# A change to a kernel

A Trainium2 kernel in Tile. Each change is traced through the code before it is run; then its result is given, and at the end why.

## The inputs

From the reference program:

~~~python
D_MODEL = 2048
BATCH = 1
SEQ = 256
DEPTH = 1
D_SSM = 1024
SSM_GROUP = 16
N_SSM_GROUPS = D_SSM // SSM_GROUP
SSM_STATE = 64
DT_MIN = 1e-3
DT_MAX = 1e-1
N_HEADS = 8
HEAD_DIM = 128
D_ATT = N_HEADS * HEAD_DIM
Q_BLOCK = 128
N_BRANCHES = 2
D_IN_PROJ = D_SSM + 3 * D_ATT + N_BRANCHES * D_MODEL
N_EXPERT_GROUPS = 4
EXPERTS_PER_GROUP = 8
N_EXPERTS = N_EXPERT_GROUPS * EXPERTS_PER_GROUP
TOP_K_IN_GROUP = 2
D_FF_EXPERT = 512
EPS = 1e-6
kernel_name = "hybrid_s5_stickbreaking_hmoe_block"
~~~

The reference program's inputs, by name, type and shape:

~~~text
x: float32 [1, 256, 2048]
attn_norm_g: float32 [1, 2048]
w_in: float32 [1, 2048, 8192]
lambda_re: float32 [1, 64, 64]
lambda_im: float32 [1, 64, 64]
log_dt: float32 [1, 64]
ssm_b_re: float32 [1, 64, 64, 16]
ssm_b_im: float32 [1, 64, 64, 16]
ssm_c_re: float32 [1, 64, 16, 64]
ssm_c_im: float32 [1, 64, 16, 64]
ssm_d: float32 [1, 1024]
w_glu: float32 [1, 1024, 1024]
q_norm_g: float32 [1, 128]
k_norm_g: float32 [1, 128]
w_branch_ssm: float32 [1, 1024, 2048]
w_branch_att: float32 [1, 1024, 2048]
w_out: float32 [1, 2048, 2048]
ffn_norm_g: float32 [1, 2048]
router_group_w: float32 [1, 2048, 4]
router_group_b: float32 [1, 4]
router_expert_w: float32 [1, 2048, 32]
router_expert_b: float32 [1, 32]
expert_w_gate: float32 [1, 32, 2048, 512]
expert_w_up: float32 [1, 32, 2048, 512]
expert_w_down: float32 [1, 32, 512, 2048]
~~~

## The kernel

This version passes the check below. Parts that the changes do not touch are left out, as marked.

~~~python
import math
from contextlib import ExitStack
import concourse.bass as bass
import concourse.tile as tile
from concourse import mybir
from concourse._compat import with_exitstack
from concourse.masks import make_identity
F32 = mybir.dt.float32
F32R = mybir.dt.float32r
I32 = mybir.dt.int32
AF = mybir.ActivationFunctionType
OP = mybir.AluOpType
AX = mybir.AxisListType
PSUM = bass.MemoryType.PSUM
P = 128
T = 256
D = 2048
EPS = 1e-6
NE = 32
CAP = 32
BIG = 1.0e4
NEG = -1.0e30
MAGIC = 12582912.0
class Meter:
    def __init__(self, eng, load, key):
        self.eng, self.load, self.key = eng, load, key
# ... lines 27 to 54 left out
def hybrid_block(ctx, tc, A, out):
    nc = tc.nc
    load = {"vec": 0.0, "act": 0.0, "pe": 0.0}
    vec = Meter(nc.vector, load, "vec")
# ... lines 59 to 61 left out
    U = [ctx.enter_context(tc.tile_pool(name=f"u{i}", bufs=1)) for i in range(10)]
    def unit(i, shape, dt, name):
        return U[i].tile(shape, dt, name=name, tag="u")
    def slot(h, shape, dt, name):
        return U[6].tile(shape, dt, name=name, tag=f"h{h}")
    cp = ctx.enter_context(tc.tile_pool(name="cp", bufs=1))
    wctx = ExitStack()
    wp = wctx.enter_context(tc.tile_pool(name="wp", bufs=3))
    pacc = ctx.enter_context(tc.tile_pool(name="pacc", bufs=4, space=PSUM))
    pbg = ctx.enter_context(tc.tile_pool(name="pbg", bufs=2, space=PSUM))
    ctx.enter_context(tc.manual_schedule())
    def acc_tile(name="acc"):
        return pacc.tile([P, 512], F32, name=name, tag="acc")
    def bg_tile(k):
        return pbg.tile([P, 512], F32, name="bg" + "ab"[k], tag="bg" + "ab"[k])
    blocks = []
    def add_block(src, nk, begin, mm, fin):
        blocks.append((src, nk, begin, mm, fin))
    subs = []
    raw_t, hl_t = {}, {}
    def dma(i):
        if i >= len(subs):
            return
        src, s = subs[i][:2]
        raw_t[i] = wp.tile([P, 2, 512], F32, name="raw", tag="raw")
        sp.dma_start(raw_t[i], src[:, 2 * s:2 * s + 2, :])
    def split(i):
        if i >= len(subs):
            return
        raw = raw_t.pop(i)
        h = wp.tile([P, 2, 512], F32R, name="wh", tag="wh")
        l = wp.tile([P, 2, 512], F32R, name="wl", tag="wl")
        act.copy(h, raw)
        vec.tensor_tensor(l, raw, h, op=OP.subtract)
        hl_t[i] = (h, l)
    xh = unit(0, [P, 16, T], F32R, "xh")
    xl = unit(1, [P, 16, T], F32R, "xl")
    xT = unit(4, [P, 16, T], F32, "xT")
    g1 = cp.tile([P, 16], F32, name="g1")
    small = cp.tile([P, 3, 32], F32, name="lamdt")
    dsk = cp.tile([P, 8], F32, name="dsk")
    qkg = cp.tile([P, 2], F32, name="qkg")
    g2 = cp.tile([P, 16], F32, name="g2")
    wrg = cp.tile([P, 16, 36], F32, name="wrg")
    rbias = cp.tile([P, 36], F32, name="rbias")
    ident = cp.tile([P, P], F32, name="ident")
    make_identity(nc, ident)
    ones = cp.tile([P, P], F32, name="ones")
    pool.memset(ones, 1.0)
    uge = cp.tile([P, P], F32, name="uge")
    pool.affine_select(out=uge, in_=ones, pattern=[[-1, P]], compare_op=OP.is_ge, fill=0.0,
                       base=0, channel_multiplier=1)
    ult = cp.tile([P, P], F32, name="ult")
    pool.affine_select(out=ult, in_=ones, pattern=[[1, P]], compare_op=OP.is_gt, fill=0.0,
                       base=0, channel_multiplier=-1)
    nmask = cp.tile([P, P], F32, name="nmask")
    pool.memset(nmask, 0.0)
    pool.affine_select(out=nmask, in_=nmask, pattern=[[1, P]], compare_op=OP.is_gt, fill=NEG,
                       base=0, channel_multiplier=-1)
    iota = cp.tile([P, 32], F32, name="iota")
    pool.iota(iota, pattern=[[1, 32]], base=0, channel_multiplier=0, allow_small_or_imprecise_dtypes=True)
    iotan = cp.tile([P, 32], F32, name="iotan")
    vec.tensor_scalar(iotan, iota, -BIG, None, op0=OP.add)
    desc = cp.tile([P, 8], F32, name="desc")
    vec.tensor_scalar(desc, iota[:, 0:8], -1.0, 8.0, op0=OP.mult, op1=OP.add)
    def rsqrt(y, v, t):
        act.activation(t, v, AF.Sqrt)
        vec.reciprocal(y, t)
        vec.tensor_tensor(t, y, y, op=OP.mult)
        vec.tensor_tensor(t, t, v, op=OP.mult)
        vec.tensor_scalar(t, t, -0.5, 1.5, op0=OP.mult, op1=OP.add)
        vec.tensor_tensor(y, y, t, op=OP.mult)
    rstd = cp.tile([P, 2], F32, name="rstd")
    rstdB = cp.tile([P, T], F32, name="rstdB")
    uy = unit(2, [P, 2, 8, T], F32, "uy")
    uT, yT = uy[:, 0], uy[:, 1]
    prog = {"step": 0}
    def b_orient(src, nk, lh, ll, fin, flag=None):
        st = {}
        def begin():
            if flag:
                need(flag)
            st["a"] = [acc_tile() for _ in range(2)]
        def mm(s, h, l):
            for kk in range(2):
                k = 2 * s + kk
                for t in range(2):
                    a = st["a"][t]
                    tt = slice(t * P, t * P + P)
                    pe.matmul(a, lh(k)[:, tt], h[:, kk], start=(k == 0), stop=False)
                    pe.matmul(a, lh(k)[:, tt], l[:, kk], start=False, stop=False)
                    pe.matmul(a, ll(k)[:, tt], h[:, kk], start=False, stop=(k == nk - 1))
        add_block(src, nk, begin, mm, lambda: fin(st["a"]))
    def a_orient(src, nk, rh, rl, fin, banks, flag=None):
        st = {}
        def begin():
            if flag:
                need(flag)
            st["a"] = banks()
        def mm(s, h, l):
            for kk in range(2):
                k = 2 * s + kk
                for m in range(4):
                    a = st["a"][m][:, 0:T]
                    mc = slice(m * P, m * P + P)
                    pe.matmul(a, h[:, kk, mc], rh(k), start=(k == 0), stop=False)
                    pe.matmul(a, h[:, kk, mc], rl(k), start=False, stop=False)
                    pe.matmul(a, l[:, kk, mc], rh(k), start=False, stop=(k == nk - 1))
        add_block(src, nk, begin, mm, lambda: fin(st["a"]))
    acc4 = lambda: [acc_tile() for _ in range(4)]
    bg4 = lambda: [bg_tile(0), bg_tile(0), bg_tile(1), bg_tile(1)]
    def u_fin(n):
        def f(a):
            for m in range(4):
                vec.tensor_tensor(uT[:, 4 * n + m, :], a[m][:, 0:T], rstdB, op=OP.mult)
            if n == 1:
                prog["u"] = True
        return f
    for n in range(2):
        a_orient(A["win"][n], 16, lambda k: xh[:, k], lambda k: xl[:, k], u_fin(n), bg4 if n == 0 else acc4)
    S = {}
    def qkv_fin(which, half):
        def f(a):
            if which == 0 and half == 0:
                S["vq"] = unit(9, [P, 4, 1024], F32, "vq")
                S["qk"] = unit(3, [P, 2, 2, 1024], F32, "qk")
            if which == 2 and half == 0:
                S["v"] = S["vq"][:, 0:2]
            for t in range(2):
                dst = (S["v"][:, t] if which == 2 else S["qk"][:, which, t])[:, 512 * half:512 * half + 512]
                act.activation(dst, a[t], AF.Copy, scale=rstd[:, t:t + 1])
            prog[("qkv", which, half)] = True
        return f
# ... lines 195 to 197 left out
    def gate_fin(which, n):
        def f(a):
            if n == 0:
                need("qkT" if which == 1 else "att")
                S["gate", which] = unit(3 if which == 1 else 4, [P, 2, D], F32, f"gate{which}")
            for t in range(2):
                act.activation(S["gate", which][:, t, 512 * n:512 * n + 512], a[t], AF.Sigmoid,
                               scale=rstd[:, t:t + 1])
        return f
    for n in range(4):
        b_orient(A["win"][12 + n], 16, lambda k: xh[:, k], lambda k: xl[:, k], gate_fin(1, n))
    YA = {}
    def att_fin(n):
        def f(a):
            c = slice(512 * n, 512 * n + 512)
            for t in range(2):
                g = S["gate", 1][:, t, c]
                vec.tensor_tensor(g, a[t], g, op=OP.mult)
        return f
# ... lines 217 to 220 left out
    def glu_fin(n):
        def f(a):
            if n == 0:
                ys = unit(7, [P, 2, 8, T], F32R, "ys")
                S["ys"] = (ys[:, 0], ys[:, 1])
            for m in range(4):
                b = 4 * n + m
                act.activation(uT[:, b], a[m][:, 0:T], AF.Sigmoid)
                vec.tensor_tensor(uT[:, b], uT[:, b], yT[:, b], op=OP.mult)
                act.copy(S["ys"][0][:, b], uT[:, b])
                vec.tensor_tensor(S["ys"][1][:, b], uT[:, b], S["ys"][0][:, b], op=OP.subtract)
        return f
# ... lines 233 to 235 left out
        def f(a):
            c = slice(512 * n, 512 * n + 512)
            if n == 0:
                S["mh"] = unit(0, [P, 16, T], F32R, "mh")
                S["ml"] = unit(1, [P, 16, T], F32R, "ml")
            for t in range(2):
                g = S["gate", 0][:, t, c]
                m = S["gate", 1][:, t, c]
                vec.tensor_tensor(g, a[t], g, op=OP.mult)
                vec.tensor_tensor(m, m, g, op=OP.add)
            for t in range(2):
                later(1, lambda t=t: merge_tr(n, t))
        return f
    def merge_tr(n, t):
        ps = bg_tile(t)
        for i in range(4):
            k = 4 * n + i
            pe.transpose(ps[:, P * i:P * i + P], S["gate", 1][:, t, P * k:P * k + P], ident)
        tt = slice(P * t, P * t + P)
        pv = ps.rearrange("p (i c) -> p i c", i=4)
        act.copy(S["mh"][:, 4 * n:4 * n + 4, tt], pv)
        vec.tensor_tensor(S["ml"][:, 4 * n:4 * n + 4, tt], pv, S["mh"][:, 4 * n:4 * n + 4, tt], op=OP.subtract)
    for n in range(4):
        b_orient(A["wbs"][n], 8, lambda k: S["ys"][0][:, k], lambda k: S["ys"][1][:, k], ssm_fin(n))
    ssq = cp.tile([P, 2, 4], F32, name="ssq")
    def out_fin(n):
        def f(a):
            c = slice(512 * n, 512 * n + 512)
            x2 = S["x2"]
            if n == 0:
                xt2 = unit(2, [P, 4, 4, T], F32, "xt2")
                S["xt2"] = [xt2[:, i] for i in range(4)]
                S["lg"] = [bg_tile(1), bg_tile(1)]
            for t in range(2):
                vec.tensor_tensor(x2[:, t, c], x2[:, t, c], a[t], op=OP.add)
            for t in range(2):
                later(1, lambda t=t: x2_tr(n, t))
            for t in range(2):
                later(2, lambda t=t: route_mm(n, t))
        return f
    def x2_tr(n, t):
        ps = bg_tile(0)
        for i in range(4):
            k = 4 * n + i
            pe.transpose(ps[:, P * i:P * i + P], S["x2"][:, t, P * k:P * k + P], ident)
        act.copy(S["xt2"][n][:, :, P * t:P * t + P], ps.rearrange("p (i c) -> p i c", i=4))
        junk = slot(n, [P, 512], F32, "junk")
        act.activation(junk, S["x2"][:, t, 512 * n:512 * n + 512], AF.Square, accum_out=ssq[:, t, n:n + 1])
    def route_mm(n, t):
        for i in range(4):
            k = 4 * n + i
            pe.matmul(S["lg"][t][:, 0:36], S["xt2"][n][:, i, P * t:P * t + P], wrg[:, k], start=(k == 0), stop=(k == 15))
    for n in range(4):
        b_orient(A["wout"][n], 16, lambda k: S["mh"][:, k], lambda k: S["ml"][:, k], out_fin(n))
    for bi, (src, nk, begin, mm, fin) in enumerate(blocks):
        for s in range(nk // 2):
            subs.append((src, s, nk, begin, mm, fin))
    def x_prep(c):
        ks = slice(4 * c, 4 * c + 4)
        for k in range(4 * c, 4 * c + 4):
            vec.tensor_scalar(xT[:, k], xT[:, k], g1[:, k:k + 1], None, op0=OP.mult)
        act.copy(xh[:, ks], xT[:, ks])
        vec.tensor_tensor(xl[:, ks], xT[:, ks], xh[:, ks], op=OP.subtract)
# ... lines 299 to 311 left out
    BC = unit(8, [P, 8, 32, 16], F32, "BC")
    xtok = unit(3, [P, 2, D], F32, "xtok")
    def side_loads():
        pool.dma_start(BC[:, 0:4], A["bc"])
        pool.dma_start(dsk, A["ssm_d"])
        pool.dma_start(qkg, A["qkg"])
        pool.dma_start(g2, A["g2"])
        pool.dma_start(wrg, A["wr"])
        pool.dma_start(rbias, A["rb"])
        prog["side"] = True
    rtmp = cp.tile([P, 3, 2], F32, name="rtmp")
    def init_stats():
        pool.dma_start(small, A["lamdt"])
        pool.dma_start(xtok[:, 0], A["x"][0])
        yield 0
        yield 0
        pool.dma_start(xtok[:, 1], A["x"][1])
        yield 0
        yield 0
        side_loads()
        yield 0
        for t in range(2):
            act.activation(xtok[:, t], xtok[:, t], AF.Square, accum_out=rtmp[:, 0, t:t + 1])
        vec.tensor_scalar(rtmp[:, 1], rtmp[:, 0], 1.0 / D, EPS, op0=OP.mult, op1=OP.add)
        rsqrt(rstd, rtmp[:, 1], rtmp[:, 2])
        yield 2.0
        ps = acc_tile()
        for t in range(2):
            pe.transpose(ps[:, P * t:P * t + P], rstd[:, t:t + 1].to_broadcast([P, P]), ident)
        vec.tensor_copy(rstdB, ps[:, 0:T])
        prog["rsb"] = True
        yield 0.5
        vec.tensor_tensor(wrg, wrg, g2[:, :, None].to_broadcast([P, 16, 36]), op=OP.mult)
        vec.tensor_scalar(qkg[:, 0:1], qkg[:, 0:1], float(P) ** -0.5, None, op0=OP.mult)
        yield 0.8
    coef = [cp.tile([P, 2, 2, 16], F32, name=f"coef{h}") for h in range(2)]
    prod = [cp.tile([P, 2, 2, 16], F32, name=f"prod{h}") for h in range(2)]
    def scan(Vs):
        at = [1, 1]
        while ("V", 0) not in prog:
            yield 0
        yield -1
        while min(at) < P:
            on = [h for h in range(2) if ("V", h) in prog and at[h] < P]
            for h in on:
                X, c = Vs[h], at[h]
                vec.tensor_tensor(prod[h], X[:, c - 1][:, :, None, :].to_broadcast([P, 2, 2, 16]), coef[h], op=OP.mult)
            for k in range(2):
                for h in on:
                    X, c = Vs[h], at[h]
                    vec.tensor_tensor(X[:, c], X[:, c], prod[h][:, k], op=OP.add)
            for h in on:
                at[h] += 1
            if len(on) == 1:
                load["vec"] += 0.4
            yield 1 if on else 0
        prog["scan"] = True
    def ssm():
        sm = unit(7, [P, 40, 32], F32, "sm")
        smi = cp.tile([P, 32], I32, name="smi")
        cnt = [0]
        def new():
            cnt[0] += 1
            return sm[:, cnt[0] - 1]
        def tt(o, a, b, op):
            vec.tensor_tensor(o, a, b, op=op)
            return o
        def mul(a, b, o=None):
            return tt(new() if o is None else o, a, b, OP.mult)
# ... lines 381 to 406 left out
        act.activation(sh, r, AF.Sin, scale=0.5)
# ... lines 408 to 423 left out
        vec.tensor_scalar(a2i, a2i, 2.0, None, op0=OP.mult)
# ... lines 425 to 431 left out
        def bc(a):
            return a[:, :, None].to_broadcast([P, 32, 16])
        bre, bim, t1, t2 = (BC[:, 4 + i] for i in range(4))
        BBD = unit(9, [P, 4, 32, 32], F32, "BBD")
        CBD = unit(5, [P, 4, 32, 32], F32, "CBD")
        pool.memset(BBD.rearrange("p a b c -> p (a b c)"), 0.0)
        pool.memset(CBD.rearrange("p a b c -> p (a b c)"), 0.0)
        def diag(X, s, g):
            return X[64 * g:64 * g + 64, s, :, 16 * g:16 * g + 16]
        def part(a, g):
            return a[64 * g:64 * g + 64]
        while "side" not in prog:
            yield 0
        Br, Bi, Cr, Ci = (BC[:, i] for i in range(4))
# ... lines 446 to 472 left out
        for g in range(2):
            vec.scalar_tensor_tensor(diag(CBD, 3, g), part(t1, g), -1.0, part(t2, g), op0=OP.mult, op1=OP.subtract)
        yield 2.4
        yield 0
        BT = unit(4, [P, 8, 4, P], F32, "BT")
        for b in range(8):
            ps = bg_tile(1)
            for s in range(4):
                pe.transpose(ps[:, P * s:P * s + P], BBD[:, s, 4 * b:4 * b + 4, :].rearrange("p a c -> p (a c)"), ident)
            act.copy(BT[:, b], ps.rearrange("p (s c) -> p s c", s=4))
            yield 0.7
        CB = cp.tile([P, 8, 32], F32, name="CB")
        ps = bg_tile(1)
        for b in range(8):
            for j in range(4):
                for s in range(2):
                    pe.matmul(ps[32 * j:32 * j + 32, 32 * b:32 * b + 32], BBD[:, s, 4 * b + j], CBD[:, s, 4 * b + j],
                              start=(s == 0), stop=(s == 1), tile_position=(0, 32 * j))
            if b % 4 == 3:
                yield 1.0
        act.copy(CB, ps[:, 0:T].rearrange("p (b c) -> p b c", b=8))
        while "u" not in prog:
            yield 0
        yield 0
        Vs = [unit(7 + h, [P, P, 2, 16], F32, f"Vs{h}") for h in range(2)]
        gens.append(scan(Vs))
        for b in range(8):
            tiles = [bg_tile(0), bg_tile(0), bg_tile(1), bg_tile(1)]
            for ri in range(2):
                for (s, par) in ((2 + ri, 0), (ri, 1)):
                    for j in range(4):
                        js = slice(32 * j, 32 * j + 32)
                        pe.matmul(tiles[j][:, P * ri:P * ri + P], BT[js, b, s], uT[js, b, par::2],
                                  start=(par == 0), stop=(par == 1), tile_position=(32 * j, 0))
            for j in range(4):
                src = tiles[j][:, 0:T].rearrange("p (r c) -> p c r", r=2)
                dst = Vs[b // 4][:, :, :, 4 * (b % 4) + j]
                act.copy(dst, src)
            if b % 4 == 3:
                prog["V", b // 4] = True
            yield 0
        while "scan" not in prog:
            yield 0
        yield 0
        for b in range(8):
            ps = bg_tile(0)
            X = Vs[b // 4]
            for par in (1, 0):
                for si in range(3 if par == 0 else 2):
                    for j in range(4):
                        js = slice(32 * j, 32 * j + 32)
                        i = 4 * (b % 4) + j
                        if par == 1:
                            pe.matmul(ps[js, P:2 * P], CBD[:, si, 4 * b + j], X[:, :, si, i],
                                      start=(si == 0), stop=(si == 1), tile_position=(0, 32 * j))
                        elif si == 0:
                            pe.matmul(ps[js, 0:P], CB[js, b], uT[js, b, 0::2], start=True, stop=False,
                                      tile_position=(32 * j, 32 * j))
                        else:
                            pe.matmul(ps[js, 1:P], CBD[:, 1 + si, 4 * b + j], X[:, 0:P - 1, si - 1, i],
                                      start=False, stop=(si == 2), tile_position=(0, 32 * j))
            pt = lambda a: a.rearrange("p (c t) -> p t c", t=2)
            vec.scalar_tensor_tensor(pt(yT[:, b]), pt(uT[:, b]), dsk[:, b:b + 1],
                                     ps[:, 0:T].rearrange("p (t c) -> p t c", t=2), op0=OP.mult, op1=OP.add)
            yield 0.4
        prog["y"] = True
        zz = unit(5, [P, 2, 8, T], F32R, "zz")
        S["z"] = (zz[:, 0], zz[:, 1])
        c0 = math.sqrt(2.0 / math.pi) * 0.044715
# ... lines 542 to 552 left out
    hst = cp.tile([P, 3, 2, 2, 8], F32, name="hst")
    def attention():
# ... lines 555 to 574 left out
        QT = [slot(h, [P, 2, T], F32, f"qkT{h}") for h in range(8)]
# ... lines 576 to 586 left out
        AT = unit(4, [P, 2, 2, 2, 3, P], F32, "AT")
        gens.insert(0, heads(QT, AT[:, 0], (0, 2)))
        gens.insert(1, heads(QT, AT[:, 1], (4, 6)))
    def heads(QT, at, firsts):
        while ("qkv", 2, 1) not in prog:
            yield 0
        if firsts[0]:
            yield -3
        v = S["v"]
        z, e = at[:, 0], at[:, 1]
        zf, ef = (a.rearrange("p i a b -> p i (a b)") for a in (z, e))
        for h0 in firsts:
            for i in range(2):
                h = h0 + i
                ps = bg_tile(1)
                pe.matmul(ps[:, 0:T], QT[h][:, 1, 0:P], QT[h][:, 0], start=True, stop=True)
                pe.matmul(ps[:, T:T + P], QT[h][:, 1, P:T], QT[h][:, 0, P:T], start=True, stop=True)
                act.copy(zf[:, i, P:T], ps[:, P:T])
                vec.tensor_tensor(z[:, i, 0:3:2], ps[:, 0:384].rearrange("p (a b) -> p a b", a=3)[:, 0:3:2],
                                  nmask[:, None, :].to_broadcast([P, 2, P]), op=OP.add)
                yield 0
            act.activation(ef, zf, AF.Abs)
            act.activation(ef, ef, AF.Exp, scale=-1.0)
            act.activation(ef, ef, AF.Ln, bias=1.0)
            yield -2
            vec.scalar_tensor_tensor(ef, zf, 0.0, ef, op0=OP.max, op1=OP.add)
            yield 0
            for i in range(2):
                ps = bg_tile(0)
                pe.matmul(ps[:, 0:T], uge, ef[:, i, 0:T], start=True, stop=False)
                pe.matmul(ps[:, P:T], ones, ef[:, i, T:384], start=False, stop=True)
                pe.matmul(ps[:, T:384], uge, ef[:, i, T:384], start=True, stop=True)
                vec.tensor_tensor(zf[:, i], zf[:, i], ps[:, 0:384], op=OP.subtract)
                yield 0
            act.activation(ef, zf, AF.Exp)
            yield -2
            ps = bg_tile(1)
            for i in range(2):
                vs = slice(P * (h0 + i), P * (h0 + i) + P)
                pe.matmul(ps[:, T * i:T * i + T], v[:, 0, vs], ef[:, i, 0:T], start=True, stop=False)
                pe.matmul(ps[:, T * i + P:T * i + T], v[:, 1, vs], ef[:, i, T:384], start=False, stop=True)
            for i in range(2):
                y = slot(h0 + i, [P, 2, T], F32R, f"ya{h0 + i}")
                act.copy(y[:, 0], ps[:, T * i:T * i + T])
                vec.tensor_tensor(y[:, 1], ps[:, T * i:T * i + T], y[:, 0], op=OP.subtract)
                YA[h0 + i] = (y[:, 0], y[:, 1])
            yield 0
        if len(YA) == 8:
            prog["att"] = True
    ring = [U[i] for i in (8, 5, 7, 4, 3, 1)]
    pieces = [(e, i) for e in range(NE) for i in range(6)]
    ptile = {}
    nextp = [0]
    def load_piece():
        n = nextp[0]
        if n >= len(pieces):
            return
        e, i = pieces[n]
        tl = ring[n % len(ring)].tile([P, 4, 1024], F32, name="ew", tag="u")
        if i < 4:
            sp.dma_start(tl, A["wgu"][e][:, 4 * i:4 * i + 4, :])
        else:
            sp.dma_start(tl, A["wd"][e][:, 4 * (i - 4):4 * (i - 4) + 4, :])
        ptile[e, i] = tl
        nextp[0] += 1
    gens = [init_stats(), attention(), ssm()]
    pend = []
    def later(d, f):
        pend.append((prog["step"] + d, f))
    def run_pend():
        k = 0
        while k < len(pend):
            if pend[k][0] <= prog["step"]:
                pend.pop(k)[1]()
            else:
                k += 1
    def need(flag):
        while flag not in prog:
            assert gens
            for g in list(gens):
                if next(g, None) is None:
                    gens.remove(g)
    SLACK = 2.0
# ... lines 670 to 673 left out
    for i in range(nsub):
        prog["step"] = i
        src, s, nk, begin, mm, fin = subs[i]
        if i == 7:
            need("rsb")
        if i in (1, 3, 5):
            x_prep((i + 1) // 2)
        split(i + 2)
# ... lines 682 to 711 left out
    wctx.close()
    rt = ctx.enter_context(tc.tile_pool(name="rt", bufs=1, reuse_waits="tile"))
    w2 = ctx.enter_context(tc.tile_pool(name="w2", bufs=1, reuse_waits="tile"))
    ring.append(w2)
    r2 = cp.tile([P, 4, 2], F32, name="r2")
    vec.tensor_reduce(r2[:, 0], ssq, axis=AX.X, op=OP.add)
    vec.tensor_scalar(r2[:, 1], r2[:, 0], 1.0 / D, EPS, op0=OP.mult, op1=OP.add)
    rsqrt(r2[:, 2], r2[:, 1], r2[:, 3])
    rs2 = r2[:, 2]
    lg = rt.tile([P, 2, 36], F32, name="lgs")
    for t in range(2):
        vec.scalar_tensor_tensor(lg[:, t], S["lg"][t][:, 0:36], rs2[:, t:t + 1], rbias, op0=OP.mult, op1=OP.add)
    R1 = rt.tile([P, 12, 2], F32, name="R1")
    R4 = rt.tile([P, 3, 2, 4], F32, name="R4")
    R8 = rt.tile([P, 6, 2, 8], F32, name="R8")
    R32 = rt.tile([P, 5, 2, 4, 8], F32, name="R32")
    def bcl(a, n):
        return a[:, :, None].to_broadcast([P, 2, n])
    def first_max(oh, x, m, tmp, one, n):
        vec.tensor_reduce(m, x, axis=AX.X, op=OP.max)
        vec.tensor_tensor(tmp, x, bcl(m, n), op=OP.is_equal)
        vec.tensor_tensor(tmp, tmp, desc[:, None, 8 - n:8].to_broadcast([P, 2, n]), op=OP.mult)
        vec.tensor_reduce(one, tmp, axis=AX.X, op=OP.max)
        vec.tensor_tensor(oh, tmp, bcl(one, n), op=OP.is_equal)
# ... lines 736 to 747 left out
    vec.scalar_tensor_tensor(el, oh1, NEG, el, op0=OP.mult, op1=OP.add)
# ... lines 749 to 753 left out
    M = R32[:, 1].rearrange("p t g e -> p t (g e)")
# ... lines 755 to 771 left out
    G = R32[:, 2].rearrange("p t g e -> p t (g e)")
# ... lines 773 to 776 left out
    vec.scalar_tensor_tensor(Go, rank, float(CAP), G, op0=OP.is_ge, op1=OP.mult)
    OV = rt.tile([P, 3, 32], F32, name="OV")
# ... lines 779 to 785 left out
    ovn = rt.tile([P, 1], F32, name="ovn")
    vec.tensor_copy(ovn, OV[:, 1, 31:32])
    vec.tensor_tensor(OV[:, 1], OV[:, 1], OV[:, 0], op=OP.mult)
    OL = rt.tile([1, 32, 32], F32, name="OL")
    one_row = lambda a: a[0:1, None, :].to_broadcast([1, 32, 32])
    io1 = rt.tile([1, 32], F32, name="io1")
    vec.tensor_scalar(io1, iota[0:1], 1.0, None, op0=OP.add)
    vec.tensor_tensor(OL, one_row(OV[:, 1]), io1[:, :, None].to_broadcast([1, 32, 32]), op=OP.is_equal)
    vec.tensor_tensor(OL, OL, one_row(iota), op=OP.mult)
    olf = rt.tile([1, 33], F32, name="olf")
    vec.tensor_reduce(olf[:, 1:33], OL, axis=AX.X, op=OP.add)
    vec.tensor_copy(olf[:, 0:1], ovn[0:1])
    oli = rt.tile([1, 33], I32, name="oli")
    vec.tensor_copy(oli, olf)
    accv = unit(0, [P, 2, D], F32, "accv")
    XB = unit(2, [P, 2, 16, P], F32, "XB")
    XE = [None, None]
    SC = [None, None]
    def gather(q):
        EQ = slot(0, [P, 2, 4, 32], F32, "EQ")
        SL = slot(1, [P, 2, P], F32, "SL")
        es = slice(4 * q, 4 * q + 4)
        vec.tensor_tensor(EQ, slotv[:, :, es][:, :, :, None].to_broadcast([P, 2, 4, 32]),
                          iotan[:, None, None, :].to_broadcast([P, 2, 4, 32]), op=OP.is_equal)
        EQf = EQ.rearrange("p t e c -> p t (e c)")
        for t in range(2):
            vec.tensor_scalar(SL[:, t], EQf[:, t], rs2[:, t:t + 1], None, op0=OP.mult)
        vec.tensor_tensor(EQ, EQ, G[:, :, es][:, :, :, None].to_broadcast([P, 2, 4, 32]), op=OP.mult)
        X = XB[:, q % 2]
        for k4 in range(4):
            ps = bg_tile(0)
            for i in range(4):
                k = 4 * k4 + i
                for t in range(2):
                    pe.matmul(ps[:, P * i:P * i + P], x2[:, t, P * k:P * k + P], SL[:, t], start=(t == 0), stop=(t == 1))
            vec.tensor_tensor(X[:, 4 * k4:4 * k4 + 4], ps.rearrange("p (i c) -> p i c", i=4),
                              g2[:, 4 * k4:4 * k4 + 4, None].to_broadcast([P, 4, P]), op=OP.mult)
        ps = bg_tile(1)
        for t in range(2):
            pe.transpose(ps[:, P * t:P * t + P], EQf[:, t], ident)
        sc = slot(2 + q % 2, [P, T], F32, "sc")
        act.copy(sc, ps[:, 0:T])
        XE[q % 2], SC[q % 2] = X, sc
    Y4 = [None]
    def expert(e):
        q, i = divmod(e, 4)
        X = XE[q % 2]
        gu = acc_tile()
        for k in range(16):
            w = ptile[e, k // 4]
            for j in range(4):
                pe.matmul(gu[32 * j:32 * j + 32, 0:T], X[:, k, 32 * i:32 * i + 32], w[:, k % 4, T * j:T * j + T],
                          start=(k == 0), stop=(k == 15), tile_position=(0, 32 * j))
            if k % 4 == 3:
                load_piece()
        sg = slot(4 + e % 2, [P, P], F32, "sg")
        act.activation(sg, gu[:, 0:P], AF.Silu)
        vec.tensor_tensor(sg, sg, gu[:, P:T], op=OP.mult)
        ht = bg_tile(1)
        pe.transpose(ht[:, 0:P], sg, ident)
        hT = slot(6 + e % 2, [P, P], F32, "hT")
        act.copy(hT, ht[:, 0:P])
        dn = acc_tile()
        for j in range(4):
            w = ptile[e, 4 + j // 2].rearrange("p a b -> p (a b)").rearrange("p (j c) -> p j c", j=2)
            for c in range(4):
                pe.matmul(dn[32 * c:32 * c + 32, :], hT[:, 32 * j:32 * j + 32], w[:, j % 2, 512 * c:512 * c + 512],
                          start=(j == 0), stop=(j == 3), tile_position=(0, 32 * c))
            if j % 2 == 1:
                load_piece()
        if i == 0:
            Y4[0] = rt.tile([P, D], F32, name="Y4")
        for c in range(4):
            dst, srcp = Y4[0][32 * i:32 * i + 32, 512 * c:512 * c + 512], dn[32 * c:32 * c + 32, :]
            if c % 2:
                vec.tensor_copy(dst, srcp)
            else:
                act.copy(dst, srcp)
    def scatter(q):
        for t in range(2):
            for n in range(4):
                ps = acc_tile()
                pe.matmul(ps, SC[q % 2][:, P * t:P * t + P], Y4[0][:, 512 * n:512 * n + 512], start=True, stop=True)
                c = slice(512 * n, 512 * n + 512)
                vec.tensor_tensor(accv[:, t, c], (x2 if q == 0 else accv)[:, t, c], ps, op=OP.add)
    while nextp[0] < len(ring):
        load_piece()
    gather(0)
    for e in range(NE):
        expert(e)
        if e % 4 == 2 and e < NE - 4:
            gather(e // 4 + 1)
        if e % 4 == 3:
            scatter(e // 4)
    XO = unit(3, [P, 16, T], F32, "XO")
    WO = [unit(u, [P, 4, 1024], F32, f"WO{u}") for u in (4, 5, 7, 2)]
# ... lines 882 to 887 left out
        for k4 in range(4):
# ... lines 889 to 926 left out
def _layout(inputs):
    import numpy as np
    g = {k: np.asarray(v) for k, v in inputs.items()}
    c = np.ascontiguousarray
    def tiles(w):
        k, n = w.shape
        return c(w.reshape(k // P, P, n // 512, 512).transpose(2, 1, 0, 3))
    def pair(a):
        return a.reshape(32, 2, 64, -1).transpose(1, 2, 0, 3).reshape(P, 32, -1)
    x = g["x"].reshape(T, D)
    out = {
# ... lines 938 to 940 left out
        "win": tiles(g["w_in"][0]),
        "lamdt": c(np.stack([pair(g["lambda_re"][0])[..., 0], pair(g["lambda_im"][0])[..., 0],
                             pair(np.repeat(g["log_dt"][0][:, None], 64, 1))[..., 0]], 1)),
        "bc": c(np.stack([pair(g["ssm_b_re"][0]), pair(g["ssm_b_im"][0]),
                          pair(g["ssm_c_re"][0].transpose(0, 2, 1)), pair(g["ssm_c_im"][0].transpose(0, 2, 1))], 1)),
        "ssm_d": c(g["ssm_d"].reshape(8, P).T),
        "qkg": c(np.stack([g["q_norm_g"][0], g["k_norm_g"][0]], 1)),
        "wglu": tiles(g["w_glu"][0]),
        "wbs": tiles(g["w_branch_ssm"][0]),
        "wba": tiles(g["w_branch_att"][0]),
        "wout": tiles(g["w_out"][0]),
# ... lines 952 to 959 left out
def kernel(**inputs):
    import concourse.bacc as _bacc
    import concourse.tile as _tile
    from concourse.bass_utils import run_bass_kernel_spmd as _run
    arrays = _layout(inputs)
    nc = _bacc.Bacc("TRN2", target_bir_lowering=False, num_devices=1)
    aps = {n: nc.dram_tensor(n, a.shape, mybir.dt.from_np(a.dtype), kind="ExternalInput").ap() for n, a in arrays.items()}
    out = nc.dram_tensor("out", (2, P, D), F32, kind="ExternalOutput").ap()
    with _tile.TileContext(nc) as tc:
        hybrid_block(tc, aps, out)
    r = _run(nc, [arrays], core_ids=[0])
    return r.results[0]["out"].reshape(1, T, D)
~~~

## The check

Each version is built for the chip and then run in the instruction-level simulator with its race detector on. The run must end, and the outputs must be finite and agree with the reference within bounds. A version can fail by a data race, a semaphore race, a deadlock, NaN or inf, wrong values, a read of memory that it has not written, or a refusal by the build. The simulator fills memory that was never written with NaN and refuses most reads of bytes that still belong to an earlier tile. Tile gives a tile its slot at its first write; tiles of one tag take their slots in the order in which the code first writes them, while other ready work may be reordered; a deadlock over slots is found when the kernel is built. The race detector takes semaphore waits and drains, with what follows from them, as order. Queue order serves between TensorE's matmuls and transposes, except in the row-tile case below; on another engine it does not order a compute instruction's write after an earlier compute instruction's read, whatever the distance. It also counts as data races, when nothing orders them, two engines on one PSUM bank and 32-partition quadrant, reads included; two matmuls from different row tiles of one tiling mode into one bank and quadrant; and two Pool instructions in which different Q7 cores both read or both write the same 16 partitions, the cores being counted from each operand's start partition. A wait on an engine's compute instruction covers its earlier compute instructions. Most reads of SBUF or PSUM bytes last written under another tensor's name are refused, padding included.

## Change 1, to the kernel above

~~~diff
--- before.py
+++ after.py
@@ -99,7 +99,7 @@
     xT = unit(4, [P, 16, T], F32, "xT")
     g1 = cp.tile([P, 16], F32, name="g1")
     small = cp.tile([P, 3, 32], F32, name="lamdt")
-    dsk = cp.tile([P, 8], F32, name="dsk")
+    dsk = cp.tile([P, 16], F32, name="dsk")
     qkg = cp.tile([P, 2], F32, name="qkg")
     g2 = cp.tile([P, 16], F32, name="g2")
     wrg = cp.tile([P, 16, 36], F32, name="wrg")
@@ -118,6 +118,19 @@
     pool.memset(nmask, 0.0)
     pool.affine_select(out=nmask, in_=nmask, pattern=[[1, P]], compare_op=OP.is_gt, fill=NEG,
                        base=0, channel_multiplier=-1)
+    perm = []
+    for i in range(2):
+        pt_ = slot(2 * i, [P, 2, P], F32, f"perm{i}")
+        pool.memset(pt_, 0.0)
+        for t in range(2):
+            pool.affine_select(out=pt_[:, t], in_=pt_[:, t], pattern=[[-2, P]], compare_op=OP.not_equal, fill=1.0,
+                               base=P * i - t, channel_multiplier=1)
+        perm.append(pt_)
+    dmask = cp.tile([P, 32], F32, name="dmask")
+    pool.memset(dmask, 0.0)
+    for i in range(4):
+        pool.affine_select(out=dmask, in_=dmask, pattern=[[-1, 32]], compare_op=OP.not_equal, fill=1.0,
+                           base=-32 * i, channel_multiplier=1)
     iota = cp.tile([P, 32], F32, name="iota")
     pool.iota(iota, pattern=[[1, 32]], base=0, channel_multiplier=0, allow_small_or_imprecise_dtypes=True)
     iotan = cp.tile([P, 32], F32, name="iotan")
@@ -132,11 +145,13 @@
         vec.tensor_scalar(t, t, -0.5, 1.5, op0=OP.mult, op1=OP.add)
         vec.tensor_tensor(y, y, t, op=OP.mult)
     rstd = cp.tile([P, 2], F32, name="rstd")
-    rstdB = cp.tile([P, T], F32, name="rstdB")
+    rstdp = cp.tile([P, 2], F32, name="rstdp")
     uy = unit(2, [P, 2, 8, T], F32, "uy")
-    uT, yT = uy[:, 0], uy[:, 1]
+    uS, yT = uy[:, 0].rearrange("p a (b c) -> p (a b) c", b=2), uy[:, 1]
+    uT = uy[:, 0]
+    uP = yT.rearrange("p (g a) (b t h) -> p (g a b) t h", g=4, a=2, b=4, t=2)
     prog = {"step": 0}
-    def b_orient(src, nk, lh, ll, fin, flag=None):
+    def b_orient(src, nk, lh, ll, fin, flag=None, par=False):
         st = {}
         def begin():
             if flag:
@@ -147,7 +162,7 @@
                 k = 2 * s + kk
                 for t in range(2):
                     a = st["a"][t]
-                    tt = slice(t * P, t * P + P)
+                    tt = slice(t, T, 2) if par else slice(t * P, t * P + P)
                     pe.matmul(a, lh(k)[:, tt], h[:, kk], start=(k == 0), stop=False)
                     pe.matmul(a, lh(k)[:, tt], l[:, kk], start=False, stop=False)
                     pe.matmul(a, ll(k)[:, tt], h[:, kk], start=False, stop=(k == nk - 1))
@@ -169,16 +184,25 @@
                     pe.matmul(a, l[:, kk, mc], rh(k), start=False, stop=(k == nk - 1))
         add_block(src, nk, begin, mm, lambda: fin(st["a"]))
     acc4 = lambda: [acc_tile() for _ in range(4)]
-    bg4 = lambda: [bg_tile(0), bg_tile(0), bg_tile(1), bg_tile(1)]
     def u_fin(n):
         def f(a):
-            for m in range(4):
-                vec.tensor_tensor(uT[:, 4 * n + m, :], a[m][:, 0:T], rstdB, op=OP.mult)
-            if n == 1:
-                prog["u"] = True
+            need("rstd")
+            for t in range(2):
+                act.activation(uP[:, 16 * n:16 * n + 16, t], a[t].rearrange("p (g h) -> p g h", h=32), AF.Copy,
+                               scale=rstdp[:, t:t + 1])
+            for c in range(2):
+                later(1 + c, lambda c=c: u_tr(2 * n + c))
         return f
+    def u_tr(c):
+        ps = bg_tile(c % 2)
+        for i in range(4):
+            b = 4 * c + i
+            pe.transpose(ps[:, P * i:P * i + P], uP[:, 2 * b:2 * b + 2].rearrange("p g t h -> p (g t h)"), ident)
+        vec.tensor_copy(uS[:, 4 * c:4 * c + 4], ps.rearrange("p (i c) -> p i c", i=4))
+        if c == 3:
+            prog["u"] = True
     for n in range(2):
-        a_orient(A["win"][n], 16, lambda k: xh[:, k], lambda k: xl[:, k], u_fin(n), bg4 if n == 0 else acc4)
+        b_orient(A["win"][n], 16, lambda k: xh[:, k], lambda k: xl[:, k], u_fin(n), par=True)
     S = {}
     def qkv_fin(which, half):
         def f(a):
@@ -322,25 +346,24 @@
     rtmp = cp.tile([P, 3, 2], F32, name="rtmp")
     def init_stats():
         pool.dma_start(small, A["lamdt"])
+        yield -3
         pool.dma_start(xtok[:, 0], A["x"][0])
-        yield 0
         yield 0
         pool.dma_start(xtok[:, 1], A["x"][1])
         yield 0
-        yield 0
         side_loads()
-        yield 0
+        yield -1
         for t in range(2):
             act.activation(xtok[:, t], xtok[:, t], AF.Square, accum_out=rtmp[:, 0, t:t + 1])
         vec.tensor_scalar(rtmp[:, 1], rtmp[:, 0], 1.0 / D, EPS, op0=OP.mult, op1=OP.add)
         rsqrt(rstd, rtmp[:, 1], rtmp[:, 2])
-        yield 2.0
-        ps = acc_tile()
         for t in range(2):
-            pe.transpose(ps[:, P * t:P * t + P], rstd[:, t:t + 1].to_broadcast([P, P]), ident)
-        vec.tensor_copy(rstdB, ps[:, 0:T])
-        prog["rsb"] = True
-        yield 0.5
+            ps = bg_tile(t)
+            for i in range(2):
+                pe.matmul(ps[:, 0:1], perm[i][:, t], rstd[:, i:i + 1], start=(i == 0), stop=(i == 1))
+            vec.tensor_copy(rstdp[:, t:t + 1], ps[:, 0:1])
+        prog["rstd"] = True
+        yield 0
         vec.tensor_tensor(wrg, wrg, g2[:, :, None].to_broadcast([P, 16, 36]), op=OP.mult)
         vec.tensor_scalar(qkg[:, 0:1], qkg[:, 0:1], float(P) ** -0.5, None, op0=OP.mult)
         yield 0.8
@@ -432,11 +455,13 @@
         def bc(a):
             return a[:, :, None].to_broadcast([P, 32, 16])
         bre, bim, t1, t2 = (BC[:, 4 + i] for i in range(4))
-        BBD = unit(9, [P, 4, 32, 32], F32, "BBD")
+        BBD = unit(9, [P, 2, 32, 2, 32], F32, "BBD")
         CBD = unit(5, [P, 4, 32, 32], F32, "CBD")
-        pool.memset(BBD.rearrange("p a b c -> p (a b c)"), 0.0)
+        pool.memset(BBD.rearrange("p a b t c -> p (a b t c)"), 0.0)
         pool.memset(CBD.rearrange("p a b c -> p (a b c)"), 0.0)
         def diag(X, s, g):
+            if X is BBD:
+                return X[64 * g:64 * g + 64, s % 2, :, 1 - s // 2, 16 * g:16 * g + 16]
             return X[64 * g:64 * g + 64, s, :, 16 * g:16 * g + 16]
         def part(a, g):
             return a[64 * g:64 * g + 64]
@@ -474,40 +499,46 @@
             vec.scalar_tensor_tensor(diag(CBD, 3, g), part(t1, g), -1.0, part(t2, g), op0=OP.mult, op1=OP.subtract)
         yield 2.4
         yield 0
-        BT = unit(4, [P, 8, 4, P], F32, "BT")
-        for b in range(8):
+        BT = unit(4, [P, 16, 2, P], F32, "BT")
+        for b in range(0, 16, 2):
             ps = bg_tile(1)
-            for s in range(4):
-                pe.transpose(ps[:, P * s:P * s + P], BBD[:, s, 4 * b:4 * b + 4, :].rearrange("p a c -> p (a c)"), ident)
-            act.copy(BT[:, b], ps.rearrange("p (s c) -> p s c", s=4))
+            for i in range(2):
+                for s in range(2):
+                    pe.transpose(ps[:, T * i + P * s:T * i + P * s + P],
+                                 BBD[:, s, 2 * (b + i):2 * (b + i) + 2].rearrange("p a t c -> p (a t c)"), ident)
+            act.copy(BT[:, b:b + 2], ps.rearrange("p (i s c) -> p i s c", i=2, s=2))
             yield 0.7
-        CB = cp.tile([P, 8, 32], F32, name="CB")
+        CB = cp.tile([P, 16, 32], F32, name="CB")
+        vec.tensor_tensor(CB, dmask[:, None, :].to_broadcast([P, 16, 32]), dsk[:, :, None].to_broadcast([P, 16, 32]),
+                          op=OP.mult)
         ps = bg_tile(1)
-        for b in range(8):
-            for j in range(4):
+        for b in range(16):
+            for i in range(2):
                 for s in range(2):
-                    pe.matmul(ps[32 * j:32 * j + 32, 32 * b:32 * b + 32], BBD[:, s, 4 * b + j], CBD[:, s, 4 * b + j],
-                              start=(s == 0), stop=(s == 1), tile_position=(0, 32 * j))
-            if b % 4 == 3:
+                    pe.matmul(ps[64 * i:64 * i + 32, 32 * b:32 * b + 32], BBD[:, s, 2 * b + i, 1], CBD[:, s, 2 * b + i],
+                              start=(s == 0), stop=(s == 1), tile_position=(0, 64 * i))
+            if b % 8 == 7:
                 yield 1.0
-        act.copy(CB, ps[:, 0:T].rearrange("p (b c) -> p b c", b=8))
+        for i in range(2):
+            r = slice(64 * i, 64 * i + 32)
+            vec.tensor_tensor(CB[r], CB[r], ps[r].rearrange("p (b c) -> p b c", b=16), op=OP.add)
         while "u" not in prog:
             yield 0
         yield 0
         Vs = [unit(7 + h, [P, P, 2, 16], F32, f"Vs{h}") for h in range(2)]
         gens.append(scan(Vs))
         for b in range(8):
-            tiles = [bg_tile(0), bg_tile(0), bg_tile(1), bg_tile(1)]
+            tiles = [bg_tile(0), bg_tile(1)]
             for ri in range(2):
-                for (s, par) in ((2 + ri, 0), (ri, 1)):
-                    for j in range(4):
-                        js = slice(32 * j, 32 * j + 32)
-                        pe.matmul(tiles[j][:, P * ri:P * ri + P], BT[js, b, s], uT[js, b, par::2],
-                                  start=(par == 0), stop=(par == 1), tile_position=(32 * j, 0))
-            for j in range(4):
-                src = tiles[j][:, 0:T].rearrange("p (r c) -> p c r", r=2)
-                dst = Vs[b // 4][:, :, :, 4 * (b % 4) + j]
-                act.copy(dst, src)
+                for i in range(2):
+                    r = slice(64 * i, 64 * i + 64)
+                    for a in range(2):
+                        pe.matmul(tiles[i][:, T * a + P * ri:T * a + P * ri + P], BT[r, 2 * b + a, ri], uS[r, 2 * b + a],
+                                  start=True, stop=True, tile_position=(64 * i, 0))
+            for i in range(2):
+                src = tiles[i].rearrange("p (a r c) -> p c r a", a=2, r=2)
+                j = 4 * (b % 4) + i
+                act.copy(Vs[b // 4][:, :, :, j:j + 3:2], src)
             if b % 4 == 3:
                 prog["V", b // 4] = True
             yield 0
@@ -518,22 +549,21 @@
             ps = bg_tile(0)
             X = Vs[b // 4]
             for par in (1, 0):
-                for si in range(3 if par == 0 else 2):
+                for si in range(3):
                     for j in range(4):
                         js = slice(32 * j, 32 * j + 32)
                         i = 4 * (b % 4) + j
-                        if par == 1:
-                            pe.matmul(ps[js, P:2 * P], CBD[:, si, 4 * b + j], X[:, :, si, i],
-                                      start=(si == 0), stop=(si == 1), tile_position=(0, 32 * j))
-                        elif si == 0:
-                            pe.matmul(ps[js, 0:P], CB[js, b], uT[js, b, 0::2], start=True, stop=False,
-                                      tile_position=(32 * j, 32 * j))
+                        r = 64 * (j % 2) + 32 * par
+                        if si == 0:
+                            pe.matmul(ps[js, P * par:P * par + P], CB[r:r + 32, 2 * b + j // 2],
+                                      uS[r:r + 32, 2 * b + j // 2], start=True, stop=False, tile_position=(r, 32 * j))
+                        elif par == 1:
+                            pe.matmul(ps[js, P:2 * P], CBD[:, si - 1, 4 * b + j], X[:, :, si - 1, i],
+                                      start=False, stop=(si == 2), tile_position=(0, 32 * j))
                         else:
                             pe.matmul(ps[js, 1:P], CBD[:, 1 + si, 4 * b + j], X[:, 0:P - 1, si - 1, i],
                                       start=False, stop=(si == 2), tile_position=(0, 32 * j))
-            pt = lambda a: a.rearrange("p (c t) -> p t c", t=2)
-            vec.scalar_tensor_tensor(pt(yT[:, b]), pt(uT[:, b]), dsk[:, b:b + 1],
-                                     ps[:, 0:T].rearrange("p (t c) -> p t c", t=2), op0=OP.mult, op1=OP.add)
+            act.copy(yT[:, b].rearrange("p (c t) -> p t c", t=2), ps[:, 0:T].rearrange("p (t c) -> p t c", t=2))
             yield 0.4
         prog["y"] = True
         zz = unit(5, [P, 2, 8, T], F32R, "zz")
@@ -588,11 +618,8 @@
         gens.insert(0, heads(QT, AT[:, 0], (0, 2)))
         gens.insert(1, heads(QT, AT[:, 1], (4, 6)))
     def heads(QT, at, firsts):
-        while ("qkv", 2, 1) not in prog:
-            yield 0
         if firsts[0]:
             yield -3
-        v = S["v"]
         z, e = at[:, 0], at[:, 1]
         zf, ef = (a.rearrange("p i a b -> p i (a b)") for a in (z, e))
         for h0 in firsts:
@@ -620,6 +647,9 @@
                 yield 0
             act.activation(ef, zf, AF.Exp)
             yield -2
+            while ("qkv", 2, 1) not in prog:
+                yield 0
+            v = S["v"]
             ps = bg_tile(1)
             for i in range(2):
                 vs = slice(P * (h0 + i), P * (h0 + i) + P)
@@ -674,8 +704,6 @@
     for i in range(nsub):
         prog["step"] = i
         src, s, nk, begin, mm, fin = subs[i]
-        if i == 7:
-            need("rsb")
         if i in (1, 3, 5):
             x_prep((i + 1) // 2)
         split(i + 2)
@@ -712,7 +740,9 @@
     wctx.close()
     rt = ctx.enter_context(tc.tile_pool(name="rt", bufs=1, reuse_waits="tile"))
     w2 = ctx.enter_context(tc.tile_pool(name="w2", bufs=1, reuse_waits="tile"))
+    w3 = ctx.enter_context(tc.tile_pool(name="w3", bufs=1, reuse_waits="tile"))
     ring.append(w2)
+    ring.append(w3)
     r2 = cp.tile([P, 4, 2], F32, name="r2")
     vec.tensor_reduce(r2[:, 0], ssq, axis=AX.X, op=OP.add)
     vec.tensor_scalar(r2[:, 1], r2[:, 0], 1.0 / D, EPS, op0=OP.mult, op1=OP.add)
@@ -786,7 +816,10 @@
     ovn = rt.tile([P, 1], F32, name="ovn")
     vec.tensor_copy(ovn, OV[:, 1, 31:32])
     vec.tensor_tensor(OV[:, 1], OV[:, 1], OV[:, 0], op=OP.mult)
-    OL = rt.tile([1, 32, 32], F32, name="OL")
+    XY = unit(2, [P, 2, 16, P], F32, "XY")
+    XB = XY[:, 0]
+    Y4 = XY[:, 1].rearrange("p a b -> p (a b)")
+    OL = Y4[0:1, 0:1024].rearrange("p (a b) -> p a b", a=32)
     one_row = lambda a: a[0:1, None, :].to_broadcast([1, 32, 32])
     io1 = rt.tile([1, 32], F32, name="io1")
     vec.tensor_scalar(io1, iota[0:1], 1.0, None, op0=OP.add)
@@ -798,8 +831,6 @@
     oli = rt.tile([1, 33], I32, name="oli")
     vec.tensor_copy(oli, olf)
     accv = unit(0, [P, 2, D], F32, "accv")
-    XB = unit(2, [P, 2, 16, P], F32, "XB")
-    XE = [None, None]
     SC = [None, None]
     def gather(q):
         EQ = slot(0, [P, 2, 4, 32], F32, "EQ")
@@ -811,33 +842,37 @@
         for t in range(2):
             vec.tensor_scalar(SL[:, t], EQf[:, t], rs2[:, t:t + 1], None, op0=OP.mult)
         vec.tensor_tensor(EQ, EQ, G[:, :, es][:, :, :, None].to_broadcast([P, 2, 4, 32]), op=OP.mult)
-        X = XB[:, q % 2]
         for k4 in range(4):
             ps = bg_tile(0)
             for i in range(4):
                 k = 4 * k4 + i
                 for t in range(2):
                     pe.matmul(ps[:, P * i:P * i + P], x2[:, t, P * k:P * k + P], SL[:, t], start=(t == 0), stop=(t == 1))
-            vec.tensor_tensor(X[:, 4 * k4:4 * k4 + 4], ps.rearrange("p (i c) -> p i c", i=4),
+            vec.tensor_tensor(XB[:, 4 * k4:4 * k4 + 4], ps.rearrange("p (i c) -> p i c", i=4),
                               g2[:, 4 * k4:4 * k4 + 4, None].to_broadcast([P, 4, P]), op=OP.mult)
+            yield
         ps = bg_tile(1)
         for t in range(2):
             pe.transpose(ps[:, P * t:P * t + P], EQf[:, t], ident)
         sc = slot(2 + q % 2, [P, T], F32, "sc")
         act.copy(sc, ps[:, 0:T])
-        XE[q % 2], SC[q % 2] = X, sc
-    Y4 = [None]
-    def expert(e):
+        SC[q % 2] = sc
+    def expert(e, gen):
         q, i = divmod(e, 4)
-        X = XE[q % 2]
         gu = acc_tile()
-        for k in range(16):
-            w = ptile[e, k // 4]
-            for j in range(4):
-                pe.matmul(gu[32 * j:32 * j + 32, 0:T], X[:, k, 32 * i:32 * i + 32], w[:, k % 4, T * j:T * j + T],
-                          start=(k == 0), stop=(k == 15), tile_position=(0, 32 * j))
-            if k % 4 == 3:
-                load_piece()
+        for k4 in range(4):
+            next(gen, None)
+            if k4 == 0:
+                next(gen, None)
+            w = ptile[e, k4]
+            for kk in range(4):
+                k = 4 * k4 + kk
+                for j in range(4):
+                    pe.matmul(gu[32 * j:32 * j + 32, 0:T], XB[:, k, 32 * i:32 * i + 32], w[:, kk, T * j:T * j + T],
+                              start=(k == 0), stop=(k == 15), tile_position=(0, 32 * j))
+            load_piece()
+        for _ in gen:
+            pass
         sg = slot(4 + e % 2, [P, P], F32, "sg")
         act.activation(sg, gu[:, 0:P], AF.Silu)
         vec.tensor_tensor(sg, sg, gu[:, P:T], op=OP.mult)
@@ -853,10 +888,8 @@
                           start=(j == 0), stop=(j == 3), tile_position=(0, 32 * c))
             if j % 2 == 1:
                 load_piece()
-        if i == 0:
-            Y4[0] = rt.tile([P, D], F32, name="Y4")
         for c in range(4):
-            dst, srcp = Y4[0][32 * i:32 * i + 32, 512 * c:512 * c + 512], dn[32 * c:32 * c + 32, :]
+            dst, srcp = Y4[32 * i:32 * i + 32, 512 * c:512 * c + 512], dn[32 * c:32 * c + 32, :]
             if c % 2:
                 vec.tensor_copy(dst, srcp)
             else:
@@ -865,16 +898,13 @@
         for t in range(2):
             for n in range(4):
                 ps = acc_tile()
-                pe.matmul(ps, SC[q % 2][:, P * t:P * t + P], Y4[0][:, 512 * n:512 * n + 512], start=True, stop=True)
+                pe.matmul(ps, SC[q % 2][:, P * t:P * t + P], Y4[:, 512 * n:512 * n + 512], start=True, stop=True)
                 c = slice(512 * n, 512 * n + 512)
                 vec.tensor_tensor(accv[:, t, c], (x2 if q == 0 else accv)[:, t, c], ps, op=OP.add)
     while nextp[0] < len(ring):
         load_piece()
-    gather(0)
     for e in range(NE):
-        expert(e)
-        if e % 4 == 2 and e < NE - 4:
-            gather(e // 4 + 1)
+        expert(e, gather(e // 4) if e % 4 == 0 else iter(()))
         if e % 4 == 3:
             scatter(e // 4)
     XO = unit(3, [P, 16, T], F32, "XO")
@@ -943,7 +973,7 @@
                              pair(np.repeat(g["log_dt"][0][:, None], 64, 1))[..., 0]], 1)),
         "bc": c(np.stack([pair(g["ssm_b_re"][0]), pair(g["ssm_b_im"][0]),
                           pair(g["ssm_c_re"][0].transpose(0, 2, 1)), pair(g["ssm_c_im"][0].transpose(0, 2, 1))], 1)),
-        "ssm_d": c(g["ssm_d"].reshape(8, P).T),
+        "ssm_d": c(np.repeat(g["ssm_d"].reshape(16, 2, 1, 32), 2, 2).reshape(16, P).T),
         "qkg": c(np.stack([g["q_norm_g"][0], g["k_norm_g"][0]], 1)),
         "wglu": tiles(g["w_glu"][0]),
         "wbs": tiles(g["w_branch_ssm"][0]),
~~~

### Trace

1. Hunks, in order.
- `dsk` grows to [P,16].
- New `perm[0..1]` [P,2,128] in U[6], tags h0 and h2; new `dmask` [P,32]; both written by Pool.
- `rstdB` becomes `rstdp` [P,2]; views `uS`, `uT` on `uy[:,0]`, `uP` on `yT`.
- `b_orient` gains `par`: stationary columns `slice(t,T,2)`.
- `u_fin` writes `uP` from acc banks; `u_tr` transposes through bga/bgb into `uS`.
- `init_stats`: yields move; `rstdp` comes from matmuls into `bg_tile(t)`.
- `BBD` becomes [P,2,32,2,32]; `diag` is adapted.
- `BT` [P,16,2,P], `CB` [P,16,32] with the D term; V stage on 64-row tiles.
- y stage: three matmuls per parity; `act.copy` into `yT`.
- `heads`: the v gate moves down.
- `need("rsb")` is removed.
- Pool `w3` joins `ring` (8 entries).
- `XY` in unit 2 holds `XB`, `Y4`, `OL`.
- `gather` becomes a generator driven by `expert`.
- Host layout of `ssm_d` becomes [P,16].

2. `perm`: is the permutation right? The affine value is `128*i - t + p - 2*c`, and the fill of 1.0 lands where it is zero, so token 128i+p equals 2c+t. `pe.matmul(ps[:, 0:1], perm[i][:, t], rstd[:, i:i + 1], ...)` sums over i=0,1 and gives `rstdp[c,t]` = rstd of token 2c+t. For t=1, c=100: token 201, i=1, p=73, and 128−1+73−200=0. Each t has its own bank, started at i=0. `memset` writes every byte first, and input and output start at partition 0, so each Q7 core keeps its 16 partitions. Each tile is 1 KiB in a tag sized for the 2 KiB `qkT`. `dmask` is 1 where p−c−32i=0, a diagonal per quadrant.

3. Removed `need("rsb")`: its role passes to `need("rstd")` at the top of `u_fin`, which is traced before `qkv_fin` reads `rstd`. The writer is therefore traced before both readers.

4. `uP`: what shape does the view have? `uy` is [P,2,8,256], so `yT` is [P,8,256]. The line is
`uP = yT.rearrange("p (g a) (b t h) -> p (g a) b t h", g=4, a=2, b=4, t=2)`.
(g a)=8 and h=256/(4·2)=32. The right side keeps `b` as its own axis and does not merge it with `(g a)`. The result has five axes, [128, 8, 4, 2, 32].

5. What do the users of `uP` need? `act.activation(uP[:, 16 * n:16 * n + 16, t], a[t].rearrange("p (g h) -> p g h", h=32), ...)` has the source [128,16,32]. That fits a four-axis view [128,32,2,32]. Against the real view:
- n=0, t=0: slice 0:16 on an axis of 8, and `t` indexes the `b` axis. If the slice is refused, the build ends here. If it is cut to 0:8, the output is [128,8,2,32] against the input [128,16,32].
- n=1: slice 16:32 lies wholly outside the axis of 8, so no 512-element destination exists.

6. `u_tr`, queued by `later(1 + c, ...)` from `u_fin(0)`: c=0, i=0, b=0 evaluates `uP[:, 0:2].rearrange("p g t h -> p (g t h)")`. The slice is [128,2,4,2,32], five axes, and the pattern names four. It also holds 2·4·2·32=512 elements per partition, where the transpose into `ps[:, 0:128]` takes 128. Later trips run off the axis: b=4 slices 8:10 and b=15 slices 30:32. This code is reached on every trace, because the ssm generator loops on `while "u" not in prog` and only `u_tr(3)` sets that flag. Whichever of steps 5 and 6 trips first, the kernel cannot be traced to its end. The finding needs no left-out line.

7. `par=True`: the stationary operand is `xh[:, k][:, t:256:2]`, 128 float32r columns with step 2. The step runs along the free axis, which is a legal later dimension. The Trainium skill does not say whether float32r weights restrict it; this stays open.

8. SSM indices, taking the intended layout: `uS[row, b]` has row = 64g+32t+h. `diag` puts s=2,3 at t=0 and s=0,1 at t=1, which matches the old pairing `((2 + ri, 0), (ri, 1))`. The `CB` matmuls use `BBD[:, s, 2 * b + i, 1]`, the plain B, and write quadrants 0 and 2, columns 32b up to 512 at b=15. The add reads only `ps[0:32]` and `ps[64:96]`, with one PSUM input. `ssm_d` repeats over t: element [b, 64g+32t+h] is d[64b+32g+h]. `CB` is read after the `"side"` gate, so the DMA into `dsk` is traced first.

9. V stage: row tile 64i writes `tiles[i]`, a bank each, so the row tiles never share a bank. For b=0: i=0 gives j=0 and columns 0:3:2 = 0,2; i=1 gives 1,3. For b=7, i=1: j=13, columns 13,15. Pair 2(2b+a)+i maps to 4(b%4)+2a+i, as the destination requires.

10. y stage: do two row tiles meet in one quadrant? For j=0, par=1 uses `tile_position=(32, 0)` and par=0 uses `(0, 0)`. Both are 32×32 tiles writing partitions 0:32 of one `bg_tile(0)`. The Trainium skill, "PSUM — Partial Sum Buffer", states that different row tiles may not access one bank together, and that software must order them. Only full-row matmuls (si=1,2) and the other j tiles lie between, with no wait on the first. A race report is possible here, at run time only. The accumulation bits are sound: the par=1 group ends before the par=0 `start=True` clears them.

11. `heads`: `v = S["v"]` now follows the gate on `("qkv", 2, 1)`. The `AT` tile in unit 4 is written earlier than before. Its order against `BT` depends on left-out lines of `attention` and is not judged.

12. `gather` inside `expert`, e=0: k4=0 calls `next` twice and writes `XB[:, 0:8]`; k4=1 writes 8:12; k4=2 writes 12:16; k4=3 runs the transposes and sets `SC[0]`. Each block is traced before the matmuls that read it. At e=4 the overwrite of `XB` follows the reads of expert 3 within one tile, which Tile tracks as write-after-read. `OL` occupies `Y4[0:1, 0:1024]` and is reduced into `olf` before expert 0 overwrites it. Four experts fill all 128 rows of `Y4` ahead of `scatter`.

13. Space: `w3` adds 4·1024·4 = 16 KiB per partition; `rt` loses `Y4` (8 KiB) and `OL` (4 KiB). `CB` grows 1 KiB while `rstdB` frees about 1 KiB. The total cannot be formed from the printed lines; a shortfall would also be a refusal by the build.

14. Weighing. The five-axis `uP` against its four-axis users (steps 4 to 6) is certain and is met while the kernel is traced, before any simulation. The row-tile pair of step 10 is only possible and comes later, as do the open points of steps 7, 11 and 13. The forecast is a refusal at build, at the `uP` slice in `u_fin` or the rearrange in `u_tr`.

Verdict before the run: the build refuses it (chance of passing: 2 in 100).

### Result

The version failed with a data race.

~~~text
PsumBankConflict: PSUM bank conflict (core 0): PE WRITE(bga_3113) and the earlier PE WRITE(bga_3113) both use PSUM bank 5, partitions 0-31, and nothing orders them: the earlier instruction is PE instruction #1261 and engine PE is only synchronized with PE instructions through #1217. PSUM collision: two Tensor Engine matmuls from different row tiles (stationary operands at SBUF partitions 32 and 0, tiling mode 32x32) write the same PSUM bank quadrant (partitions 0-31 and 0-31) without ordering. The PE array runs different row tiles of one tiling mode concurrently; on trn2 this is NRT error 1004 (PSUM_COLLISION) at 4 or more fp32 columns per matmul and silently wrong sums at 1-2 columns.
Prior Instruction I-3114 :  PE Matmult out=[dt.float32@bga_3113_set+128:[[512, 32], [1, 128]]] in=[dt.float32@uy_163_set+131072:[[4096, 32], [1, 128]], dt.float32@CB_762_set+16384:[[512, 32], [1, 32]]] start_tensor_calc=True stop_tensor_calc=False tile_size=(32, 32) tile_position=(32, 0) 
Current Instruction I-3126 :  PE Matmult out=[dt.float32@bga_3113_set:[[512, 32], [1, 128]]] in=[dt.float32@uy_163_set:[[4096, 32], [1, 128]], dt.float32@CB_762_set:[[512, 32], [1, 32]]] start_tensor_calc=True stop_tensor_calc=False tile_size=(32, 32) tile_position=(0, 0) 
~~~

## Trying a fix

Step 10 found it: the earlier write, PE instruction #1261 (I-3114, position (32, 0)), is `par=1`; the current I-3126 (position (0, 0)) is `par=0`. Both fill bga_3113, bank 5, partitions 0-31. Each parity needs its own bank, as each V-stage row tile has.

~~~diff
--- before.py
+++ after.py
@@ -547,7 +547,8 @@
         yield 0
         for b in range(8):
-            ps = bg_tile(0)
+            pp = [bg_tile(0), bg_tile(1)]
             X = Vs[b // 4]
             for par in (1, 0):
+                ps = pp[par]
                 for si in range(3):
                     for j in range(4):
@@ -564,5 +565,6 @@
                             pe.matmul(ps[js, 1:P], CBD[:, 1 + si, 4 * b + j], X[:, 0:P - 1, si - 1, i],
                                       start=False, stop=(si == 2), tile_position=(0, 32 * j))
-            act.copy(yT[:, b].rearrange("p (c t) -> p t c", t=2), ps[:, 0:T].rearrange("p (t c) -> p t c", t=2))
+            for par in range(2):
+                act.copy(yT[:, b, par::2], pp[par][:, P * par:P * par + P])
             yield 0.4
         prog["y"] = True
~~~

Within a tile each quadrant now meets one 32-row tile only, and reuse of a bank waits for the copy out of it. Each parity keeps its columns and its own `start=True`. One bank of each tag is held, with no yield before the copies, so a slot deadlock is unlikely. The extra `act.copy` may shift the metered interleaving of generators, and faults later in the run could have been hidden; both are small risks. Chance of passing: 85 in 100.

The patched version passed the check.

The run confirms that the reported conflict is gone and that none followed it; the patched version was not run on a chip. The patch cures the fault: a quadrant of either bank now meets one 32x32 row tile. It keeps all of the change, adds no wait between the parities, and gives up a second bank, from tag `bgb`, and one `act.copy` more per `b`.

## Why change 1 failed

The rule that decides comes from the check: queue order serves between TensorE's matmuls and transposes except across row tiles, and two row tiles of one tiling mode may not write one PSUM bank and quadrant without a wait or an explicit drain. Disjoint columns do not excuse them. Before the change only `par == 0` had a 32x32 matmul, so each quadrant of a `ps` saw one such row tile.

The Trainium skill, "PSUM — Partial Sum Buffer", measured error 1004 for such pairs at 4 or more columns; these write 128. Whether the eleven matmuls in between, eight of them full-row, would keep this pair apart on a chip was not run. The page also quotes the vendor's rule per bank, wider than the check's bank and quadrant; the patched version still has different row tiles on different quadrants of one bank.

The trace in hindsight. Step 10 found the exact pair but graded it: "A race report is possible here". The check's wording and r = 32 against r = 0 on one `js`, with "no wait on the first", were enough to decide it.

Step 14 ranked steps 4 to 6 above it as "certain", and they rest on a misquoted line. Step 4 gives the right side as `p (g a) b t h`; the diff has `p (g a b) t h`, which does merge `b`. With g·a·b = 4·2·4 = 32 the view is [128, 32, 2, 32], four axes, just what step 5 says its source fits. So step 5's "no 512-element destination exists" is false: 16:32 lies inside the axis of 32. Its n=0 bullet is false too: 0:16 fits that axis, and `t` indexes the `t` axis, not `b`. In step 6, `uP[:, 0:2]` has four axes and 2·2·32 = 128 elements, and b=15 slices 30:32, still inside. "The kernel cannot be traced to its end" is false as well: the build completed and the simulation reached the y stage.

The patched version keeps the `uP` lines and passes. The lines behind the open points of steps 7, 11 and 13 are unchanged in it too, so none of them fails the check. A forecast that rests on one quoted line calls for comparing that quote with the diff before it is called certain.

To carry over. When a change makes the row part of `tile_position` depend on a new loop variable, list for each PSUM bank and quadrant every row tile of one tiling mode that writes it. Two different ones without a wait or an explicit drain between them conflict under the check, even on disjoint columns and with other matmuls in between.
